# A change to a kernel

A Trainium2 kernel in Tile. Each change is traced through the code before it is run; then its result is given, and at the end why.

## The inputs

From the reference program:

~~~python
D_MODEL = 1024
BATCH = 1
SEQ = 1024
DEPTH = 2
CONV_WIDTH_MIX = D_MODEL // 2
CONV_GROUPS = 8
CONV_K = 3
DIFF_HEADS = 4
DIFF_HEAD_DIM = 64
DIFF_WIDTH = DIFF_HEADS * 2 * DIFF_HEAD_DIM
IN_WIDTH = 3 * CONV_WIDTH_MIX + 3 * DIFF_WIDTH
SPLITS = [CONV_WIDTH_MIX, 2 * CONV_WIDTH_MIX, 3 * CONV_WIDTH_MIX,
          3 * CONV_WIDTH_MIX + DIFF_WIDTH, 3 * CONV_WIDTH_MIX + 2 * DIFF_WIDTH]
Q_BLOCK = 128
ROPE_THETA = 10000.0
SUBLN_EPS = 1e-5
RWKV_HEAD = 64
RWKV_HEADS = D_MODEL // RWKV_HEAD
LORA_DECAY = 64
LORA_AAA = 64
LORA_MV = 32
LORA_GATE = 160
GN_EPS = 64e-5
D_FF = 2816
FFN_CONV_K = 3
DN_ALPHA = (2 * DEPTH) ** 0.25
DN_BETA = (8 * DEPTH) ** -0.25
LN_EPS = 1e-5
N_EVEN = (DEPTH + 1) // 2
N_ODD = DEPTH // 2
kernel_name = 'hybrid_shortconv_diffattn_rwkv7_deepnorm'
~~~

The reference program's inputs, by name, type and shape:

~~~text
x: float32 [1, 1024, 1024]
ev_w_in: float32 [1, 1024, 3072]
ev_conv_w: float32 [1, 3, 512]
ev_lam_q1: float32 [1, 64]
ev_lam_k1: float32 [1, 64]
ev_lam_q2: float32 [1, 64]
ev_lam_k2: float32 [1, 64]
ev_subln_g: float32 [1, 128]
ev_w_out: float32 [1, 1024, 1024]
rw_mix: float32 [1, 6, 1024]
rw_w_r: float32 [1, 1024, 1024]
rw_w_k: float32 [1, 1024, 1024]
rw_w_v: float32 [1, 1024, 1024]
rw_w_o: float32 [1, 1024, 1024]
rw_w0: float32 [1, 1024]
rw_w1: float32 [1, 1024, 64]
rw_w2: float32 [1, 64, 1024]
rw_a0: float32 [1, 1024]
rw_a1: float32 [1, 1024, 64]
rw_a2: float32 [1, 64, 1024]
rw_g1: float32 [1, 1024, 160]
rw_g2: float32 [1, 160, 1024]
rw_k_k: float32 [1, 1024]
rw_k_a: float32 [1, 1024]
rw_r_k: float32 [1, 16, 64]
rw_gn_g: float32 [1, 1024]
rw_gn_b: float32 [1, 1024]
rw_v0: float32 [0, 1024]
rw_v1: float32 [0, 1024, 32]
rw_v2: float32 [0, 32, 1024]
ffn_w_up: float32 [2, 1024, 5632]
ffn_conv_w: float32 [2, 3, 5632]
ffn_conv_b: float32 [2, 5632]
ffn_w_down: float32 [2, 2816, 1024]
ln1_g: float32 [2, 1024]
ln1_b: float32 [2, 1024]
ln2_g: float32 [2, 1024]
ln2_b: float32 [2, 1024]
~~~

## The kernel

This version passes the check below. Parts that the changes do not touch are left out, as marked.

~~~python
import math
from contextlib import ExitStack
import numpy as np
import concourse.bass as bass
import concourse.tile as tile
from concourse import mybir
from concourse._compat import with_exitstack
F32 = mybir.dt.float32
F32R = mybir.dt.float32r
AF = mybir.ActivationFunctionType
ALU = mybir.AluOpType
AX = mybir.AxisListType
P = 128
T = 1024
D = 1024
KT = D // P
FF = 2816
NC = FF // P
ALPHA = 4.0 ** 0.25
LN_EPS = 1e-5
GN_EPS = 64e-5
SUB_EPS = 1e-5
LAM_INIT = 0.8 - 0.6 * math.exp(-0.0)
DECAY_C = math.exp(-0.5)
NEG = -1.0e30
AHEAD = 1500
# ... lines 27 to 36 left out
NPAR = _n
class Kern:
    def __init__(self, ctx, tc, ins, out):
        self.ctx, self.tc, self.nc = ctx, tc, tc.nc
        self.ins, self.out = ins, out
        nc = self.nc
        self.uid = 0
        self.pu = ctx.enter_context(tc.tile_pool(name="pu", bufs=40))
        self.pw = ctx.enter_context(tc.tile_pool(name="pw", bufs=6))
        self.pr = ctx.enter_context(tc.tile_pool(name="pr", bufs=2))
        self.ph = ctx.enter_context(tc.tile_pool(name="ph", bufs=2))
        self.ps = ctx.enter_context(tc.tile_pool(name="ps", bufs=4))
        self.pc = ctx.enter_context(tc.tile_pool(name="pc", bufs=1))
        self.pA = ctx.enter_context(tc.tile_pool(name="pA", bufs=2, space=bass.MemoryType.PSUM))
        self.pB = ctx.enter_context(tc.tile_pool(name="pB", bufs=4, space=bass.MemoryType.PSUM))
        self.pd = ctx.enter_context(tc.tile_pool(name="pd", bufs=1, space=bass.MemoryType.DRAM))
        self.par = self.pc.tile([P, NPAR], F32, name="par")
        nc.sync.dma_start(self.par, ins["par"])
        self.ident = self.pc.tile([P, P], F32, name="ident")
        nc.sync.dma_start(self.ident, ins["ident"])
        self.mhalf = self.pc.tile([P, 16], F32, name="mhalf")
        nc.vector.memset(self.mhalf, -0.5)
    def nm(self, s):
        self.uid += 1
        return f"{s}_{self.uid}"
    def U(self, s="u", dt=F32, shape=(P, 1024)):
        return self.pu.tile(list(shape), dt, tag="u", name=self.nm(s))
    def W(self, s="w", dt=F32R):
        return self.pw.tile([P, 1024], dt, tag="w", name=self.nm(s))
    def RAW(self, s="raw"):
        return self.pr.tile([P, 1024], F32, tag="raw", name=self.nm(s))
    def H(self, s="h"):
        return self.ph.tile([P, 512], F32, tag="h", name=self.nm(s))
    def S(self, w, s="s", tag=None, bufs=None):
        kw = {"bufs": bufs} if bufs else {}
        return self.ps.tile([P, w], F32, tag=tag or f"s{w}", name=self.nm(s), **kw)
    def A(self, s="psA"):
        return self.pA.tile([P, 1024], F32, tag="A", name=self.nm(s))
    def B(self, s="psB"):
        return self.pB.tile([P, 512], F32, tag="B", name=self.nm(s))
    def pc_(self, name, i=0):
        o, w = _cols[name]
        return self.par[:, o + i:o + i + 1]
    def split(self, raw, hi, lo):
        self.nc.scalar.copy(hi, raw)
        self.nc.vector.tensor_sub(lo, raw, hi.bitcast(F32))
    def load_split(self, src, alloc, s="w"):
        raw = self.RAW()
        self.nc.sync.dma_start(raw, src)
        hi, lo = alloc(s + "h", F32R), alloc(s + "l", F32R)
        self.split(raw, hi, lo)
        return hi, lo
    def mm3(self, ps, ah, al, bh, bl, first, last):
        nc = self.nc
        nc.tensor.matmul(ps, ah, bh, start=first, stop=False)
        nc.tensor.matmul(ps, ah, bl, start=False, stop=False)
        nc.tensor.matmul(ps, al, bh, start=False, stop=last)
    def split_half(self, src, s="x"):
        t = self.U(s, F32R)
        self.nc.scalar.copy(t[:, :512], src)
        self.nc.vector.tensor_sub(t[:, 512:], src, t[:, :512].bitcast(F32))
        return t
    def col_tile(self, ps, wh, wl, xs, h):
        for kt in range(KT):
            ks = slice(kt * P, kt * P + P)
            x = xs[h][kt]
            self.mm3(ps, wh[:, ks], wl[:, ks], x[:, :512], x[:, 512:], kt == 0, kt == KT - 1)
# ... lines 104 to 114 left out
    def ln_norm(self, r):
        mv, rs = self.ln_stats(r)
        self.nc.vector.tensor_scalar(r, r, mv[:, 0:1], rs, ALU.subtract, ALU.mult)
        return r
    def bc_row(self, src_row, scale=None):
        t = self.U("bc")
        self.nc.sync.dma_start(t, src_row.broadcast_to([P, D]))
        if scale is not None:
            self.nc.gpsimd.tensor_scalar(t, t, scale, 0.0, ALU.mult, ALU.add)
        return t
    def ln_affine(self, dst, z, gbc, bbc, eng):
        eng.tensor_tensor(dst, z, gbc, op=ALU.mult)
        eng.tensor_tensor(dst, dst, bbc, op=ALU.add)
    def to_channels(self, zs, half, gname, bname, xs=None, xf=None):
        nc = self.nc
        hs = slice(half * 512, half * 512 + 512)
        for kt in range(KT):
            ps = self.B("tp")
            for j in range(4):
                nc.tensor.transpose(ps[:, j * P:j * P + P], zs[j][:, kt * P:kt * P + P], self.ident)
            dst = xf[kt][:, hs] if xf is not None else self.H("xfull")
            nc.scalar.activation(dst, ps, AF.Identity, bias=self.pc_(bname, kt), scale=self.pc_(gname, kt))
            if xs is not None:
                x = self.U("x", F32R)
                nc.vector.tensor_copy(x[:, :512], dst)
                nc.vector.tensor_sub(x[:, 512:], dst, x[:, :512].bitcast(F32))
                xs[half].append(x)
    def ffn(self, l, xs, acc, tail):
        nc = self.nc
        wup, wdn = self.ins["wup"], self.ins["wdn"]
        groups = [list(range(2 * i, 2 * i + 2)) for i in range(9)] + [[18, 19, 20, 21]]
        bname, wname = f"f{l}b", f"f{l}w"
        for gi, grp in enumerate(groups):
            gt, wd = [], []
            for c in grp:
                wd.append(self.load_split(wdn[l, c], self.U, "wd"))
                cv = []
                for part in range(2):
                    ct = part * NC + c
                    wh, wl = self.load_split(wup[l, ct], self.W, "wu")
                    ps = self.A("up")
                    for h in range(2):
                        self.col_tile(ps[:, h * 512:h * 512 + 512], wh, wl, xs, h)
                    cc = self.U("cv")
                    nc.scalar.activation(cc, ps, AF.Identity, bias=self.pc_(bname, ct), scale=self.pc_(wname, 88 + ct))
                    nc.vector.scalar_tensor_tensor(cc[:, 1:], ps[:, :T - 1], self.pc_(wname, 44 + ct), cc[:, 1:], ALU.mult, ALU.add)
                    nc.vector.scalar_tensor_tensor(cc[:, 2:], ps[:, :T - 2], self.pc_(wname, ct), cc[:, 2:], ALU.mult, ALU.add)
                    if part == 0:
                        nc.scalar.activation(cc, cc, AF.Silu)
                    cv.append(cc)
                nc.vector.tensor_mul(cv[1], cv[0], cv[1])
                gh, gl = self.U("gh", F32R), self.U("gl", F32R)
                self.split(cv[1], gh, gl)
                gt.append((gh, gl))
            last = gi == len(groups) - 1
            n = len(grp)
            for t in range(8):
                tsl = slice(t * P, t * P + P)
                for dh in range(2):
                    ds_ = slice(dh * 512, dh * 512 + 512)
                    ps = self.B("dn")
                    for i in range(n):
                        self.mm3(ps, gt[i][0][:, tsl], gt[i][1][:, tsl], wd[i][0][:, ds_], wd[i][1][:, ds_], i == 0, i == n - 1)
                    nc.vector.tensor_add(acc[t][:, ds_], acc[t][:, ds_], ps)
                if last:
                    tail(t, acc[t])
    def make_tail(self, gi, bi, row, mode):
        nc = self.nc
        res = {"acc": [], "z": []}
        if mode == "out":
            res["g"], res["b"] = self.bc_row(row[0]), self.bc_row(row[1])
        else:
            res["g"], res["b"] = self.bc_row(row[0], ALPHA), self.bc_row(row[1], ALPHA)
        def tail(t, r):
            z = self.ln_norm(r)
            if mode == "out":
                o = self.U("o")
                self.ln_affine(o, z, res["g"], res["b"], nc.vector if t >= 5 else nc.gpsimd)
                nc.sync.dma_start(self.out[t * P:t * P + P, :], o)
                return
            if t == 0:
                if mode == "hl":
                    res["xs"] = [[], []]
                else:
                    res["xf"] = [self.U("xf") for _ in range(KT)]
            res["z"].append(z)
            an = self.U("acc")
            self.ln_affine(an, z, res["g"], res["b"], nc.gpsimd)
            if mode == "f32":
                nc.sync.dma_start(res["spill"][t], an)
            else:
                res["acc"].append(an)
            if t % 4 == 3:
                zs = res["z"][t - 3:t + 1]
                self.to_channels(zs, t // 4, gi, bi, res.get("xs"), res.get("xf"))
        return tail, res
    def out_proj(self, w, yhl, resid, tail):
        nc = self.nc
        ws = [self.load_split(w[kt], self.W if kt < 3 else self.U, "wo") for kt in range(KT)]
        for t in range(8):
            r = self.U("res")
            nc.sync.dma_start(r, resid[t])
            for dh in range(2):
                ds_ = slice(dh * 512, dh * 512 + 512)
                ps = self.B("op")
                for kt in range(KT):
                    yh, yl = yhl(kt, t)
                    self.mm3(ps, yh, yl, ws[kt][0][:, ds_], ws[kt][1][:, ds_], kt == 0, kt == KT - 1)
                tail(t, r, dh, ps)
    def mixer0(self):
        nc, ins = self.nc, self.ins
        xs = [[], []]
        for kt in range(KT):
            raw = self.RAW()
            nc.sync.dma_start(raw, ins["xT"][kt])
            for h in range(2):
                xs[h].append(self.split_half(raw[:, h * 512:h * 512 + 512]))
        cosT = self.U("cos")
        sinT = self.U("sin")
        mneg = self.pc.tile([P, P], F32, tag="sq", name="mneg")
        ones = self.pc.tile([P, 1], F32, name="ones")
# ... lines 236 to 239 left out
        subg = self.pc.tile([P, 1], F32, name="subg")
        nc.gpsimd.tensor_scalar(subg, self.pc_("subg"), 1.0 - LAM_INIT, 0.0, ALU.mult, ALU.add)
        lamt = self.H("lam")
        lamv = lamt[:, 0:256].rearrange("p (a b) -> p a b", b=64)
        nc.sync.dma_start(lamv, ins["lam"].broadcast_to([P, 4, 64]))
        lam = self.pc.tile([P, 4], F32, name="lam")
# ... lines 246 to 256 left out
        def proj_half(w, h):
            ps = self.B("pj")
            self.col_tile(ps, w[0], w[1], xs, h)
            return ps
# ... lines 261 to 319 left out
        def softmax_tile(hd, i, ats, sub):
            L = (i + 1) * P
# ... lines 322 to 386 left out
        def seq(*gens):
            for g in gens:
                yield from g
        def run_all(g):
            for _ in g:
                pass
        run_all(seq(qk_unit(0, 0), qk_unit(0, 1), v_unit(0)))
        for hd in range(4):
            if hd < 3:
                fill = seq(qk_unit(hd + 1, 0), qk_unit(hd + 1, 1), v_unit(hd + 1), conv_unit(hd))
            else:
                fill = seq(conv_unit(3))
            attention(hd, lambda: (next(fill, None), next(fill, None)))
            run_all(fill)
        return self.token_operand(ya + yb)
    def token_operand(self, fs):
        ys = [[self.split_half(f[:, h * 512:h * 512 + 512], "y") for f in fs] for h in range(2)]
        def get(kt, t):
            y, o = ys[t // 4][kt], (t % 4) * P
            return y[:, o:o + P], y[:, 512 + o:512 + o + P]
        return get
    def rwkv(self, xf):
        nc, ins = self.nc, self.ins
        pc, pd = self.pc, self.pd
        par = self.par
        mixo = _cols["mix"][0]
        der = pc.tile([P, 80], F32, name="der")
        nc.vector.tensor_scalar(der[:, 0:48], par[:, mixo:mixo + 48], -1.0, 1.0, ALU.mult, ALU.add)
        for i, n in enumerate(("w0", "a0", "ka")):
            o = _cols[n][0]
            nc.vector.tensor_scalar(der[:, 48 + 8 * i:56 + 8 * i], par[:, o:o + 8], 0.5, 0.0, ALU.mult, ALU.add)
        nc.vector.tensor_scalar(der[:, 72:80], der[:, 64:72], -1.0, 1.0, ALU.mult, ALU.add)
        onem = lambda i: der[:, i:i + 1]
        hw0, ha0, hka, omk = (lambda c: der[:, 48 + c:49 + c]), (lambda c: der[:, 56 + c:57 + c]), (lambda c: der[:, 64 + c:65 + c]), (lambda c: der[:, 72 + c:73 + c])
        ind = pc.tile([P, 2], F32, name="ind")
        nc.sync.dma_start(ind, ins["ind"])
        blk = pc.tile([P, P], F32, tag="sq", name="blk")
        nc.sync.dma_start(blk, ins["blk"])
        msk = pc.tile([P, P], F32, name="msk")
        nc.sync.dma_start(msk, ins["msk"])
        gc = pc.tile([P, 2, 2, 2, 16], F32, name="gc")
        gateS = [pd.tile([4, P, T], F32, name=f"gateS{i}") for i in range(2)]
        rTS = [pd.tile([P, T], F32, name=f"rTS{i}") for i in range(8)]
        boS = [pd.tile([P, T], F32, name=f"boS{i}") for i in range(8)]
        xfS = [pd.tile([P, T], F32, name=f"xfS{i}") for i in range(8)]
        for kt in range(KT):
            nc.sync.dma_start(xfS[kt], xf[kt])
        bvS = [pd.tile([4, P, T], F32, name=f"bvS{i}") for i in range(2)]
        vS = [pd.tile([8, P, 512], F32, name=f"vS{i}") for i in range(2)]
        kS = [[pd.tile([4, P, 2, 512], F32, name=f"kS{q}_{i}") for i in range(2)] for q in range(4)]
        def variant(i, kt):
            xm = self.U("xm")
            x = xf[kt]
            if i == 3:
                x = self.U("xf")
                nc.sync.dma_start(x, xfS[kt])
            nc.scalar.activation(xm, x, AF.Identity, scale=onem(i * 8 + kt))
            nc.vector.scalar_tensor_tensor(xm[:, 1:], x[:, :T - 1], self.pc_("mix", i * 8 + kt), xm[:, 1:], ALU.mult, ALU.add)
            return xm
        def lora1(i, js):
            pss = []
            lws = []
            for j in js:
                lw = self.W("lw", F32)
                nc.sync.dma_start(lw, ins["lo1"][j])
                lws.append(lw)
                pss.append(self.A("lo"))
            for kt in range(KT):
                xm = variant(i, kt)
                for lw, ps in zip(lws, pss):
                    for h in range(2):
                        hs = slice(h * 512, h * 512 + 512)
                        nc.tensor.matmul(ps[:, hs], lw[:, kt * P:kt * P + P], xm[:, hs], start=kt == 0, stop=kt == KT - 1)
            return pss
        ga, gb = lora1(5, (2, 3))
        gf = self.U("gf")
        nc.scalar.activation(gf, ga, AF.Tanh, scale=0.5)
        nc.vector.tensor_scalar(gf, gf, 0.5, 0.5, ALU.mult, ALU.add)
        gah, gal = self.U("gah", F32R), self.U("gal", F32R)
        self.split(gf, gah, gal)
        gf2 = self.U("gf2")
        nc.scalar.activation(gf2, gb, AF.Tanh, scale=0.5)
        nc.vector.tensor_scalar(gf2, gf2, 0.5, 0.5, ALU.mult, ALU.add)
        gst, tmp = self.U("gst", F32R), self.U("gtmp", F32R)
        nc.scalar.copy(tmp, gf2)
        nc.scalar.copy(gst, gf2)
        nc.vector.tensor_sub(gst[32:64, :], gf2[32:64, :], tmp[32:64, :].bitcast(F32))
        w2a = self.load_split(ins["lo2"][2], self.W, "g2")
        raw = self.RAW()
        nc.sync.dma_start(raw, ins["lo2"][3])
        w2b, tmp = self.W("g2b"), self.W("g2t")
        nc.scalar.copy(tmp, raw)
        nc.scalar.copy(w2b[0:64, :], raw[0:64, :])
        nc.vector.tensor_sub(w2b[64:96, :], raw[64:96, :], tmp[64:96, :].bitcast(F32))
        for ct in range(8):
            cs = slice(ct * P, ct * P + P)
            ps = self.A("gt")
            for h in range(2):
                hs = slice(h * 512, h * 512 + 512)
                nc.tensor.matmul(ps[:, hs], w2a[0][:, cs], gah[:, hs], start=True, stop=False)
                nc.tensor.matmul(ps[:, hs], w2a[0][:, cs], gal[:, hs], start=False, stop=False)
                nc.tensor.matmul(ps[:, hs], w2a[1][:, cs], gah[:, hs], start=False, stop=False)
                nc.tensor.matmul(ps[:, hs], w2b[0:96, cs], gst[0:96, hs], start=False, stop=True)
            g = self.U("gate")
            nc.scalar.copy(g, ps)
            nc.sync.dma_start(gateS[ct // 4][ct % 4], g)
        def project(i, w, evac):
            xs = [[], []]
            for kt in range(KT):
                xm = variant(i, kt)
                for h in range(2):
                    xs[h].append(self.split_half(xm[:, h * 512:h * 512 + 512], "xv"))
            for ct in range(8):
                wh, wl = self.load_split(w[ct], self.W, "wp")
                ps = self.A("pr")
                for h in range(2):
                    self.col_tile(ps[:, h * 512:h * 512 + 512], wh, wl, xs, h)
                evac(ct, ps)
                yield
        def r_evac(ct, ps):
            f = self.U("rT")
            nc.scalar.copy(f, ps)
            nc.sync.dma_start(rTS[ct], f)
        for _ in project(0, ins["wr"], r_evac):
            pass
        hid = self.U("hidlo", F32R)
        (wps,) = lora1(1, (0,))
        th = self.U("th")
        nc.scalar.activation(th, wps, AF.Tanh)
        whi = self.U("whi", F32R)
        nc.scalar.copy(whi, th)
        nc.vector.tensor_sub(hid[0:64, :], th[0:64, :], whi[0:64, :].bitcast(F32))
        (aps,) = lora1(4, (1,))
        ahi = self.U("ahi", F32R)
        nc.scalar.copy(ahi, aps)
        nc.vector.tensor_sub(hid[64:128, :], aps[64:128, :], ahi[64:128, :].bitcast(F32))
        def lora2_w(j, lo_first):
            raw = self.RAW()
            nc.sync.dma_start(raw, ins["lo2"][j])
            st, tmp = self.U("l2s", F32R), self.U("l2t", F32R)
            hi, lo = (slice(64, 128), slice(0, 64)) if lo_first else (slice(0, 64), slice(64, 128))
            nc.scalar.copy(tmp, raw)
            nc.scalar.copy(st[hi, :], raw[hi, :])
            nc.vector.tensor_sub(st[lo, :], raw[lo, :], tmp[lo, :].bitcast(F32))
            return st
        w2s = lora2_w(0, False)
        a2s = lora2_w(1, True)
        cmask = self.U("cmask")
        nc.sync.dma_start(cmask, ins["cmask"].broadcast_to([P, T]))
        ch = lambda ap: ap.rearrange("p (c s) -> p c s", s=64)
        ch2 = lambda ap: ap.rearrange("p (c a s) -> p c a s", a=2, s=64)
        qac = lambda ap: ap.rearrange("p (q a c s) -> p q a c s", q=2, a=2, s=64)
        qc = lambda ap: ap.rearrange("p (q c s) -> p q c s", q=2, s=64)
        half = lambda h: slice(h * 64, h * 64 + 64)
        def lora2(st, rows, hi, cs):
            pss = []
            for h in range(2):
# ... lines 544 to 549 left out
        def k_evac(ct, psk):
# ... lines 551 to 553 left out
            nc.scalar.activation(sq, kk, AF.Square)
            psa = lora2(a2s, slice(64, 128), ahi, cs)
            ta = self.U("ta")
            for h in range(2):
                nc.scalar.activation(ta[:, h * 512:h * 512 + 512], psa[h], AF.Tanh, scale=0.5, bias=ha0(ct))
            nc.scalar.activation(kp, ta, AF.Identity, scale=hka(ct), bias=omk(ct))
            nc.vector.tensor_mul(kp, kp, psk)
            psw = lora2(w2s, slice(0, 64), whi, cs)
            e1 = self.U("e1")
            e2 = self.U("e2")
            for h in range(2):
                nc.scalar.activation(e1[:, h * 512:h * 512 + 512], psw[h], AF.Tanh, scale=0.5, bias=hw0(ct))
            nc.gpsimd.tensor_scalar(e1, e1, 0.5, 0.5, ALU.mult, ALU.add)
            nc.vector.tensor_tensor_scan(e2, cmask, e1, 0.0, ALU.mult, ALU.add)
            nc.scalar.activation(e1, e2, AF.Exp, scale=-DECAY_C)
            nc.scalar.activation(e2, e2, AF.Exp, scale=DECAY_C)
            for hd in range(2):
                nc.scalar.copy(gc[half(ct % 4 // 2), ct // 4, ct % 2, hd, :], ch(e1)[hd * 64:hd * 64 + 64, :, 63])
            pss = self.B("ss")
            for t in range(8):
                nc.tensor.matmul(pss[:, 2 * t:2 * t + 2], sq[:, t * P:t * P + P], ind, start=True, stop=True)
            rs = self.S(16, "krs")
            nc.vector.tensor_scalar(rs, pss[:, :16], 1e-24, None, ALU.max)
            nc.gpsimd.tensor_tensor(rs, rs, self.mhalf, op=ALU.pow)
            yield
            rx = self.U("rx")
            nc.gpsimd.tensor_scalar(rx.rearrange("p (h o) -> p h o", o=64), rs.rearrange("p (h o) -> p h o", o=1).broadcast_to([P, 16, 64]), 1.0, 0.0, ALU.mult, ALU.add)
            for h in range(2):
                pt = self.B("kb")
                for j in range(4):
                    t = h * 4 + j
                    nc.tensor.transpose(pt[:, j * P:j * P + P], rx[:, t * P:t * P + P], self.ident)
                hs = slice(h * 512, h * 512 + 512)
                nc.vector.tensor_mul(kk[:, hs], kk[:, hs], pt)
            rT = self.U("rT")
            nc.sync.dma_start(rT, rTS[ct])
            ar = [self.U("ar") for _ in range(2)]
            for h in range(2):
                hs = slice(h * 512, h * 512 + 512)
                av, kv, ev = qac(ar[h]), qc(kk[:, hs]), qc(e1[:, hs])
                for q in range(2):
                    nc.vector.scalar_tensor_tensor(av[:, q, 0, :, 1:], kv[:, q, :, 1:], -1.0, ev[:, q, :, :63], ALU.mult, ALU.mult)
                nc.vector.tensor_scalar(av[:, :, 0, :, 0], kv[:, :, :, 0], -1.0, None, ALU.mult)
                nc.vector.tensor_mul(ar[h].rearrange("p (q a s) -> p q a s", q=2, a=2)[:, :, 1, :], rT[:, hs].rearrange("p (q s) -> p q s", q=2), e1[:, hs].rearrange("p (q s) -> p q s", q=2))
            nc.vector.scalar_tensor_tensor(ta, ta, 1.0, kk, ALU.add, ALU.mult)
            bk = [self.U("bk") for _ in range(2)]
            for h in range(2):
# ... lines 601 to 605 left out
            for h in range(2):
                for qq in range(2):
                    q = 2 * h + qq
                    for o, src in ((0, ar[h]), (1, bk[h])):
                        nc.sync.dma_start(kS[q][ct // 4][ct % 4, :, o], src[:, qq * 512:qq * 512 + 512])
            nc.vector.scalar_tensor_tensor(kp, kp, self.pc_("rk", ct), rT, ALU.mult, ALU.mult)
            nc.sync.dma_start(boS[ct], kp)
            yield
        parts = []
        def k_step(ct, psk):
            if parts:
                next(parts[-1])
            parts.append(k_evac(ct, psk))
            next(parts[-1])
        for _ in project(2, ins["wk"], k_step):
            pass
        next(parts[-1])
        def v_evac(ct, ps):
            f = self.U("vT")
            nc.scalar.copy(f, ps)
            bv = self.U("bv")
            nc.sync.dma_start(bv, boS[ct])
            o = self.U("vtok")
            for h in range(2):
                hs = slice(h * 512, h * 512 + 512)
                pt = self.B("vt")
                for j in range(4):
                    nc.tensor.transpose(pt[:, j * P:j * P + P], f[:, (h * 4 + j) * P:(h * 4 + j + 1) * P], self.ident)
                nc.scalar.copy(o[:, hs], pt)
            nc.sync.dma_start(vS[ct // 4][:, :, ct % 4 * P:ct % 4 * P + P].rearrange("t p c -> p t c"), o.rearrange("p (t c) -> p t c", c=P))
            for h in range(2):
                hs = slice(h * 512, h * 512 + 512)
                pt = self.B("bo")
                nc.tensor.matmul(pt, blk, bv[:, hs], start=True, stop=True)
                nc.vector.tensor_mul(bv[:, hs], f[:, hs], pt)
            nc.sync.dma_start(bvS[ct // 4][ct % 4], bv)
        ST = pc.tile([P, 2, 256], F32, name="ST")
        nc.gpsimd.memset(ST, 0.0)
        YS = [[pd.tile([P, 1024], F32, name=f"YS{q}_{i}") for i in range(2)] for q in range(4)]
        mbc = [msk[:, j * 64:j * 64 + 64].rearrange("p (o b t) -> p o b t", o=1, b=1).broadcast_to([P, 2, 2, 64]) for j in range(2)]
        Z = [self.W("z", F32) for _ in range(2)]
        for z in Z:
            nc.gpsimd.memset(z, 0.0)
        def prepare1(q, g, u):
            XS, AR, BKT = [], [], []
            tD = pd.tile([2, 32, 32, 32], F32, name=self.nm("tD"))
# ... lines 652 to 685 left out
            G = self.U("G")
# ... lines 687 to 690 left out
            R = self.W("R", F32)
# ... lines 692 to 706 left out
            tT = pd.tile([2, 32, 16, 2, 32], F32, name=self.nm("tT"))
            tU = pd.tile([32, 32, 32], F32, name=self.nm("tU"))
# ... lines 709 to 713 left out
        def prepare2(q, g, u):
            XS, tT, tU = u["XS"], u["tT"], u["tU"]
            TT = self.U("TT")
# ... lines 717 to 744 left out
            XV = []
            RB = self.U("rb")
# ... lines 747 to 758 left out
        def chunks(work, pump):
            ps_ = self.A("sq")
            po_ = self.B("po")
            at = []
            for w, (i, c) in enumerate(work):
                (q, g), u = units[i], U_[i]
                if c == 0:
                    u["O"] = self.U("O")
                    for s in range(2):
                        nc.scalar.copy(u["XV"][s][half(s), 0:256], ST[half(s), g, :])
                at.append((q, g, u, c, ps_[:, w * 512:w * 512 + 512], po_[:, w * 256:w * 256 + 256]))
            xss = []
            with hot():
                for q, g, u, c, ps, po in at:
                    for n, s, F, o, _ in heads:
                        nc.tensor.matmul(ps[F, n * 64:n * 64 + 64], u["XS"][s][:, o + c * 64:o + c * 64 + 64], u["XV"][s][:, c * 256 + n * 64:c * 256 + n * 64 + 64], start=True, stop=True)
                    xs = self.S(256, "xs")
                    nc.scalar.copy(xs, ps[:, 0:256])
                    xss.append(xs)
            for w, (q, g, u, c, ps, po) in enumerate(at):
                for n, s, F, _, _ in heads:
                    nc.tensor.matmul(po[F, n * 64:n * 64 + 64], u["RB"][F, n * 256 + c * 64:n * 256 + c * 64 + 64], u["XV"][s][F, c * 256 + n * 64:c * 256 + n * 64 + 64], start=w == 0 and n == 0, stop=False)
            pump()
            with hot():
                for (q, g, u, c, ps, po), xs in zip(at, xss):
                    for n, s, F, o, _ in heads:
                        nc.tensor.matmul(ps[F, 256 + n * 64:320 + n * 64], u["TT"][F, o + c * 64:o + c * 64 + 64], xs[F, n * 64:n * 64 + 64], start=True, stop=True)
                    for s in range(2):
                        nc.scalar.copy(u["XV"][s][half(s), c * 256:c * 256 + 256], ps[half(s), 256:512])
            pump()
            with hot():
                for q, g, u, c, ps, po in at:
                    if q == 3 and c == 3:
                        continue
                    for n, s, F, _, o in heads:
                        nc.tensor.matmul(ps[F, n * 64:n * 64 + 64], u["BKT"][s][:, o + c * P:o + c * P + 64], u["XV"][s][:, c * 256 + n * 64:c * 256 + n * 64 + 64], start=True, stop=True)
                    sm = self.S(256, "sm")
                    nc.vector.tensor_add(sm, ps[:, 0:256], ST[:, g, :])
                    gv = lambda F: gc[F, g, :, :, 4 * q + c:4 * q + c + 1].rearrange("p a h o -> p (a h) o").broadcast_to([F.stop - F.start, 4, 64])
                    v4 = lambda ap: ap.rearrange("p (n v) -> p n v", v=64)
                    if c < 3:
                        for s in range(2):
                            F = half(s)
                            nc.vector.tensor_tensor(v4(u["XV"][s][F, c * 256 + 256:c * 256 + 512]), v4(sm[F, :]), gv(F), op=ALU.mult)
                    eng = nc.gpsimd if c < 3 else nc.vector
                    eng.tensor_tensor(v4(ST[:, g, :]), v4(sm), gv(slice(0, P)), op=ALU.mult)
            pump()
            for w, (q, g, u, c, ps, po) in enumerate(at):
                for n, s, F, o, _ in heads:
                    nc.tensor.matmul(po[F, n * 64:n * 64 + 64], u["AR"][s][:, o + c * 64:o + c * 64 + 64], u["XV"][s][:, c * 256 + n * 64:c * 256 + n * 64 + 64], start=False, stop=w == len(at) - 1 and n == 3)
            for q, g, u, c, ps, po in at:
                nc.scalar.copy(u["O"][:, c * 256:c * 256 + 256], po)
            pump()
        def finish(q, g, O):
            bv, gt = self.RAW("bv"), self.RAW("gt")
            for t, src in ((bv, bvS), (gt, gateS)):
                nc.sync.dma_start(t.rearrange("p (i t) -> p i t", i=4), src[g][:, :, q * 256:q * 256 + 256].rearrange("i p t -> p i t"))
            Ov = O.rearrange("p (h v) -> p h v", v=64)
            mu = self.S(16, "gmu")
            nc.vector.tensor_reduce(mu, Ov, axis=AX.X, op=ALU.add)
            nc.vector.tensor_scalar(mu, mu, 1.0 / 64, None, ALU.mult)
            bc = lambda t: t.rearrange("p (h o) -> p h o", o=1).broadcast_to([P, 16, 64])
            nc.gpsimd.tensor_tensor(Ov, Ov, bc(mu), op=ALU.subtract)
            yield
            Y = self.W("Y", F32)
            nc.scalar.activation(Y, O, AF.Square)
            vr = self.S(16, "gvr")
            nc.vector.tensor_reduce(vr, Y.rearrange("p (h v) -> p h v", v=64), axis=AX.X, op=ALU.add)
            nc.vector.tensor_scalar(vr, vr, 1.0 / 64, GN_EPS, ALU.mult, ALU.add)
            nc.gpsimd.tensor_tensor(vr, vr, self.mhalf, op=ALU.pow)
            nc.gpsimd.tensor_tensor(Ov, Ov, bc(vr), op=ALU.mult)
            yield
            for i in range(2):
                pt = self.B("yt")
                for c in range(4):
                    nc.tensor.transpose(pt[:, c * P:c * P + P], O[:, c * 256 + i * P:c * 256 + i * P + P], self.ident)
                for s in range(2):
                    pr = 2 * s + i
                    kt = 4 * g + pr
                    nc.scalar.activation(Y[:, pr * 256:pr * 256 + 256].rearrange("p (c t) -> p c t", t=64), pt.rearrange("p (c s t) -> p c s t", s=2, t=64)[:, :, s, :],
                                         AF.Identity, scale=self.pc_("gng", kt), bias=self.pc_("gnb", kt))
                yield
            nc.gpsimd.tensor_tensor(Y, Y, bv, op=ALU.add)
            nc.gpsimd.tensor_tensor(Y, Y, gt, op=ALU.mult)
            nc.sync.dma_start(YS[q][g], Y)
            yield
        def drain(gen, n=1000, box=None):
            for _ in range(n):
                try:
                    next(gen)
                except StopIteration as e:
                    return e.value
        units = [(q, g) for q in range(4) for g in range(2)]
        n_u = len(units)
        U_ = [{} for _ in range(n_u)]
        none = iter(())
        p1 = lambda i: prepare1(*units[i], U_[i]) if i < n_u else none
        p2 = lambda i: prepare2(*units[i], U_[i]) if i < n_u else none
        def chain(*gens):
            for gen in gens:
                yield from gen
        pre = chain(p1(0), p2(0), p1(1))
        vgen = project(3, ins["wv"], v_evac)
        for ct in range(8):
            drain(vgen, 1)
            drain(pre, 2)
        drain(vgen)
        drain(pre)
        tail = none
        for i in range(n_u + 1):
            g1, g2, tl = p1(i + 2), p2(i + 1), tail
            count = [0]
            def pump():
                p = count[0]
                count[0] += 1
                if p in (0, 4, 5, 6):
                    drain(g2, 1)
                drain(g1, 1)
                if p in (0, 2, 4, 5, 7):
                    drain(tl, 1)
            for h in range(2):
                chunks(([(i - 1, 2 + h)] if i else []) + ([(i, h)] if i < n_u else []), pump)
            drain(tl)
            drain(g2)
            drain(g1)
            tail = finish(*units[i - 1], U_[i - 1]["O"]) if i else none
        drain(tail)
        hl = [[self.load_split(YS[q][g], self.U, "yh") for g in range(2)] for q in range(4)]
        def get(kt, t):
            h, l = hl[t // 2][kt // 4]
            o = (kt % 4) * 256 + (t % 2) * P
            return h[:, o:o + P], l[:, o:o + P]
        return get
def build(tc, ins, out, stop=None):
    with ExitStack() as ctx:
        k = Kern(ctx, tc, ins, out)
        nc = k.nc
        def res_tail(alpha, tail):
            def f(t, r, dh, ps):
                ds_ = slice(dh * 512, dh * 512 + 512)
                nc.vector.scalar_tensor_tensor(r[:, ds_], r[:, ds_], alpha, ps, ALU.mult, ALU.add)
                if dh == 1:
                    tail(t, r)
            return f
        y0 = k.mixer0()
        tail, r0 = k.make_tail("l0g", "l0b", (ins["lng"][0:1, :], ins["lnb"][0:1, :]), "hl")
        x = ins["x"]
        k.out_proj(ins["wout"], y0, [x[t * P:t * P + P, :] for t in range(8)], res_tail(ALPHA, tail))
        if stop == "m0":
            for t in range(8):
                nc.sync.dma_start(out[t * P:t * P + P, :], r0["acc"][t])
            return
        if stop == "f0":
            tail, r1 = k.make_tail("l1g", "l1b", (ins["lng"][1:2, :], ins["lnb"][1:2, :]), "out")
            k.ffn(0, r0["xs"], r0["acc"], tail)
            return
        tail, r1 = k.make_tail("l1g", "l1b", (ins["lng"][1:2, :], ins["lnb"][1:2, :]), "f32")
        r1["spill"] = [k.pd.tile([P, D], F32, name=f"resS{t}") for t in range(8)]
        k.ffn(0, r0["xs"], r0["acc"], tail)
        y1 = k.rwkv(r1["xf"])
        tail, r2 = k.make_tail("l2g", "l2b", (ins["lng"][2:3, :], ins["lnb"][2:3, :]), "hl")
        k.out_proj(ins["wo"], y1, r1["spill"], res_tail(1.0, tail))
        if stop == "m1":
            for t in range(8):
                nc.sync.dma_start(out[t * P:t * P + P, :], r2["acc"][t])
            return
        tail, _ = k.make_tail(None, None, (ins["lng"][3:4, :], ins["lnb"][3:4, :]), "out")
        k.ffn(1, r2["xs"], r2["acc"], tail)
def pack(inputs):
    f = {n: np.asarray(v) for n, v in inputs.items()}
    o = {}
    x = f["x"][0]
    o["x"] = np.ascontiguousarray(x)
    o["xT"] = np.ascontiguousarray(x.T).reshape(KT, P, T)
    def cols(w):
        n = w.shape[1] // P
        return np.ascontiguousarray(w.reshape(KT, P, n, P).transpose(2, 1, 0, 3)).reshape(n, P, KT * P)
    o["win"] = cols(f["ev_w_in"][0])
    o["wout"] = np.ascontiguousarray(f["ev_w_out"][0]).reshape(KT, P, D)
    o["wup"] = np.stack([cols(f["ffn_w_up"][l]) for l in range(2)])
    o["wdn"] = np.ascontiguousarray(f["ffn_w_down"]).reshape(2, NC, P, D)
    for n, s in (("wr", "rw_w_r"), ("wk", "rw_w_k"), ("wv", "rw_w_v")):
        o[n] = cols(f[s][0])
    o["wo"] = np.ascontiguousarray(f["rw_w_o"][0]).reshape(KT, P, D)
    def lo1(w, reps):
        w = np.concatenate([w] * reps, axis=1)
        w = np.concatenate([w, w[:, :P - w.shape[1]]], axis=1) if w.shape[1] < P else w
        return np.ascontiguousarray(w.reshape(KT, P, P).transpose(1, 0, 2)).reshape(P, KT * P)
# ... lines 947 to 965 left out
    lng = np.stack([f["ln1_g"][0], f["ln2_g"][0], f["ln1_g"][1], f["ln2_g"][1]])
    lnb = np.stack([f["ln1_b"][0], f["ln2_b"][0], f["ln1_b"][1], f["ln2_b"][1]])
# ... lines 968 to 980 left out
    i = np.arange(P)
    o["mneg"] = np.where(i[None, :] <= i[:, None], 0.0, NEG).astype(np.float32)
    o["ind"] = (i[:, None] // 64 == np.arange(2)[None, :]).astype(np.float32)
    o["blk"] = (i[:, None] // 64 == i[None, :] // 64).astype(np.float32)
    s_, t_ = i[:, None] % 64, i[None, :] % 64
    o["msk"] = np.where(i[None, :] < 64, s_ < t_, s_ <= t_).astype(np.float32)
    o["cmask"] = (np.arange(T)[None, :] % 64 != 0).astype(np.float32)
    return {n: np.ascontiguousarray(v) for n, v in o.items()}
def kernel(**inputs):
    import concourse.bacc as bacc
    from concourse.bass_utils import run_bass_kernel_spmd
    arrays = pack(inputs)
    nc = bacc.Bacc("TRN2", target_bir_lowering=False, num_devices=1)
    ins = {n: nc.dram_tensor(n, a.shape, mybir.dt.from_np(a.dtype), kind="ExternalInput").ap() for n, a in arrays.items()}
    out = nc.dram_tensor("out", (T, D), F32, kind="ExternalOutput").ap()
    with tile.TileContext(nc) as tc:
        build(tc, ins, out)
    r = run_bass_kernel_spmd(nc, [arrays], core_ids=[0])
    return r.results[0]["out"].reshape(1, T, D)
~~~

## The check

Each version is built for the chip and then run in the instruction-level simulator with its race detector on. The run must end, and the outputs must be finite and agree with the reference within bounds. A version can fail by a data race, a semaphore race, a deadlock, NaN or inf, wrong values, a read of memory that it has not written, or a refusal by the build. The simulator fills memory that was never written with NaN and refuses most reads of bytes that still belong to an earlier tile. Tile gives a tile its slot at its first write; tiles of one tag take their slots in the order in which the code first writes them, while other ready work may be reordered; a deadlock over slots is found when the kernel is built. The race detector takes semaphore waits and drains, with what follows from them, as order. Queue order serves between TensorE's matmuls and transposes, except in the row-tile case below; on another engine it does not order a compute instruction's write after an earlier compute instruction's read, whatever the distance. It also counts as data races, when nothing orders them, two engines on one PSUM bank and 32-partition quadrant, reads included; two matmuls from different row tiles of one tiling mode into one bank and quadrant; and two Pool instructions in which different Q7 cores both read or both write the same 16 partitions, the cores being counted from each operand's start partition. A wait on an engine's compute instruction covers its earlier compute instructions. Most reads of SBUF or PSUM bytes last written under another tensor's name are refused, padding included.

## Change 1, to the kernel above

~~~diff
--- before.py
+++ after.py
@@ -1,3 +1,4 @@
+import itertools
 import math
 from contextlib import ExitStack
 import numpy as np
@@ -208,9 +209,10 @@
                 zs = res["z"][t - 3:t + 1]
                 self.to_channels(zs, t // 4, gi, bi, res.get("xs"), res.get("xf"))
         return tail, res
-    def out_proj(self, w, yhl, resid, tail):
+    def out_proj(self, w, yhl, resid, tail, in_w=3):
         nc = self.nc
-        ws = [self.load_split(w[kt], self.W if kt < 3 else self.U, "wo") for kt in range(KT)]
+        ws = [self.load_split(w[kt], self.W if kt < in_w else self.U, "wo") for kt in range(KT)]
+        yield
         for t in range(8):
             r = self.U("res")
             nc.sync.dma_start(r, resid[t])
@@ -221,6 +223,7 @@
                     yh, yl = yhl(kt, t)
                     self.mm3(ps, yh, yl, ws[kt][0][:, ds_], ws[kt][1][:, ds_], kt == 0, kt == KT - 1)
                 tail(t, r, dh, ps)
+            yield
     def mixer0(self):
         nc, ins = self.nc, self.ins
         xs = [[], []]
@@ -405,7 +408,7 @@
             y, o = ys[t // 4][kt], (t % 4) * P
             return y[:, o:o + P], y[:, 512 + o:512 + o + P]
         return get
-    def rwkv(self, xf):
+    def rwkv(self, xf, then):
         nc, ins = self.nc, self.ins
         pc, pd = self.pc, self.pd
         par = self.par
@@ -434,43 +437,108 @@
         bvS = [pd.tile([4, P, T], F32, name=f"bvS{i}") for i in range(2)]
         vS = [pd.tile([8, P, 512], F32, name=f"vS{i}") for i in range(2)]
         kS = [[pd.tile([4, P, 2, 512], F32, name=f"kS{q}_{i}") for i in range(2)] for q in range(4)]
-        def variant(i, kt):
+        def variant(i, kt, x=None, h=None, eng=None):
             xm = self.U("xm")
-            x = xf[kt]
-            if i == 3:
-                x = self.U("xf")
-                nc.sync.dma_start(x, xfS[kt])
-            nc.scalar.activation(xm, x, AF.Identity, scale=onem(i * 8 + kt))
-            nc.vector.scalar_tensor_tensor(xm[:, 1:], x[:, :T - 1], self.pc_("mix", i * 8 + kt), xm[:, 1:], ALU.mult, ALU.add)
+            x = xf[kt] if x is None else x
+            o, n = (0, T) if h is None else (h * 512, 512)
+            nc.scalar.activation(xm[:, :n], x[:, o:o + n], AF.Identity, scale=onem(i * 8 + kt))
+            f = 0 if o else 1
+            (eng or nc.vector).scalar_tensor_tensor(xm[:, f:n], x[:, o + f - 1:o + n - 1], self.pc_("mix", i * 8 + kt), xm[:, f:n], ALU.mult, ALU.add)
             return xm
-        def lora1(i, js):
-            pss = []
-            lws = []
-            for j in js:
-                lw = self.W("lw", F32)
-                nc.sync.dma_start(lw, ins["lo1"][j])
-                lws.append(lw)
-                pss.append(self.A("lo"))
-            for kt in range(KT):
-                xm = variant(i, kt)
-                for lw, ps in zip(lws, pss):
-                    for h in range(2):
-                        hs = slice(h * 512, h * 512 + 512)
-                        nc.tensor.matmul(ps[:, hs], lw[:, kt * P:kt * P + P], xm[:, hs], start=kt == 0, stop=kt == KT - 1)
+        def ahead(items, make, n=2):
+            made = []
+            for j in range(len(items) + n):
+                if j < len(items):
+                    made.append(make(items[j]))
+                if j >= n:
+                    yield items[j - n], made[j - n]
+        def split2(src):
+            t = self.U("xv", F32R)
+            nc.vector.tensor_copy(t[:, :512], src)
+            nc.vector.tensor_sub(t[:, 512:], src, t[:, :512].bitcast(F32))
+            return t
+        def spread(i, src=None):
+            xs = [[], []]
+            def make(kt):
+                x = None
+                if src is not None:
+                    x = self.U("xf")
+                    nc.sync.dma_start(x, src[kt])
+                return variant(i, kt, x, eng=nc.gpsimd)
+            for kt, xm in ahead(range(KT), make):
+                for h in range(2):
+                    xs[h].append(split2(xm[:, h * 512:h * 512 + 512]))
+                yield
+            return xs
+        def lora1(steps):
+            lws, pss = {}, {}
+            for i, js in steps:
+                for j in js:
+                    lws[j] = self.W("lw", F32)
+                    nc.sync.dma_start(lws[j], ins["lo1"][j])
+                    pss[j] = [self.B("lo") for _ in range(2)]
+            yield
+            for kt, xms in ahead(range(KT), lambda kt: [variant(i, kt) for i, _ in steps]):
+                for (i, js), xm in zip(steps, xms):
+                    for j in js:
+                        for h in range(2):
+                            nc.tensor.matmul(pss[j][h], lws[j][:, kt * P:kt * P + P], xm[:, h * 512:h * 512 + 512], start=kt == 0, stop=kt == KT - 1)
+                yield
             return pss
-        ga, gb = lora1(5, (2, 3))
-        gf = self.U("gf")
-        nc.scalar.activation(gf, ga, AF.Tanh, scale=0.5)
-        nc.vector.tensor_scalar(gf, gf, 0.5, 0.5, ALU.mult, ALU.add)
-        gah, gal = self.U("gah", F32R), self.U("gal", F32R)
-        self.split(gf, gah, gal)
-        gf2 = self.U("gf2")
-        nc.scalar.activation(gf2, gb, AF.Tanh, scale=0.5)
-        nc.vector.tensor_scalar(gf2, gf2, 0.5, 0.5, ALU.mult, ALU.add)
-        gst, tmp = self.U("gst", F32R), self.U("gtmp", F32R)
-        nc.scalar.copy(tmp, gf2)
-        nc.scalar.copy(gst, gf2)
-        nc.vector.tensor_sub(gst[32:64, :], gf2[32:64, :], tmp[32:64, :].bitcast(F32))
+        hid = self.U("hidlo", F32R)
+        whi, ahi = self.U("whi", F32R), self.U("ahi", F32R)
+        gah, gal, gst = self.U("gah", F32R), self.U("gal", F32R), self.U("gst", F32R)
+        def loras():
+            pss = yield from lora1([(5, (2, 3))])
+            gf, gf2, tmp = self.U("gf"), self.U("gf2"), self.U("gtmp", F32R)
+            for j, g in ((2, gf), (3, gf2)):
+                for h in range(2):
+                    nc.scalar.activation(g[:, h * 512:h * 512 + 512], pss[j][h], AF.Tanh, scale=0.5)
+                nc.vector.tensor_scalar(g, g, 0.5, 0.5, ALU.mult, ALU.add)
+            self.split(gf, gah, gal)
+            nc.vector.tensor_copy(tmp, gf2)
+            nc.vector.tensor_copy(gst, gf2)
+            nc.vector.tensor_sub(gst[32:64, :], gf2[32:64, :], tmp[32:64, :].bitcast(F32))
+            yield
+            pss = yield from lora1([(1, (0,)), (4, (1,))])
+            th = self.U("th")
+            for h in range(2):
+                hs = slice(h * 512, h * 512 + 512)
+                nc.scalar.activation(th[:, hs], pss[0][h], AF.Tanh)
+                nc.scalar.copy(ahi[:, hs], pss[1][h])
+                nc.vector.tensor_sub(hid[64:128, hs], pss[1][h][64:128, :], ahi[64:128, hs].bitcast(F32))
+            nc.vector.tensor_copy(whi, th)
+            nc.vector.tensor_sub(hid[0:64, :], th[0:64, :], whi[0:64, :].bitcast(F32))
+        def project(xs, w, evac):
+            for ct in range(8):
+                wh, wl = self.load_split(w[ct], self.W, "wp")
+                ps = self.A("pr")
+                for h in range(2):
+                    self.col_tile(ps[:, h * 512:h * 512 + 512], wh, wl, xs, h)
+                    if h == 0:
+                        yield
+                evac(ct, ps)
+                yield
+        def drain(gen, n=1000):
+            for _ in range(n):
+                try:
+                    next(gen)
+                except StopIteration as e:
+                    return e.value
+        def r_evac(ct, ps):
+            f = self.U("rT")
+            nc.scalar.copy(f, ps)
+            nc.sync.dma_start(rTS[ct], f)
+        xs = [[], []]
+        for h in range(2):
+            for kt, xm in ahead(range(KT), lambda kt: variant(0, kt, h=h, eng=nc.gpsimd)):
+                xs[h].append(split2(xm[:, :512]))
+        lo = loras()
+        for _ in project(xs, ins["wr"], r_evac):
+            drain(lo, 1)
+            drain(lo, 1)
+        drain(lo)
+        xs = drain(spread(2))
         w2a = self.load_split(ins["lo2"][2], self.W, "g2")
         raw = self.RAW()
         nc.sync.dma_start(raw, ins["lo2"][3])
@@ -490,36 +558,6 @@
             g = self.U("gate")
             nc.scalar.copy(g, ps)
             nc.sync.dma_start(gateS[ct // 4][ct % 4], g)
-        def project(i, w, evac):
-            xs = [[], []]
-            for kt in range(KT):
-                xm = variant(i, kt)
-                for h in range(2):
-                    xs[h].append(self.split_half(xm[:, h * 512:h * 512 + 512], "xv"))
-            for ct in range(8):
-                wh, wl = self.load_split(w[ct], self.W, "wp")
-                ps = self.A("pr")
-                for h in range(2):
-                    self.col_tile(ps[:, h * 512:h * 512 + 512], wh, wl, xs, h)
-                evac(ct, ps)
-                yield
-        def r_evac(ct, ps):
-            f = self.U("rT")
-            nc.scalar.copy(f, ps)
-            nc.sync.dma_start(rTS[ct], f)
-        for _ in project(0, ins["wr"], r_evac):
-            pass
-        hid = self.U("hidlo", F32R)
-        (wps,) = lora1(1, (0,))
-        th = self.U("th")
-        nc.scalar.activation(th, wps, AF.Tanh)
-        whi = self.U("whi", F32R)
-        nc.scalar.copy(whi, th)
-        nc.vector.tensor_sub(hid[0:64, :], th[0:64, :], whi[0:64, :].bitcast(F32))
-        (aps,) = lora1(4, (1,))
-        ahi = self.U("ahi", F32R)
-        nc.scalar.copy(ahi, aps)
-        nc.vector.tensor_sub(hid[64:128, :], aps[64:128, :], ahi[64:128, :].bitcast(F32))
         def lora2_w(j, lo_first):
             raw = self.RAW()
             nc.sync.dma_start(raw, ins["lo2"][j])
@@ -569,15 +607,16 @@
             nc.scalar.activation(e2, e2, AF.Exp, scale=DECAY_C)
             for hd in range(2):
                 nc.scalar.copy(gc[half(ct % 4 // 2), ct // 4, ct % 2, hd, :], ch(e1)[hd * 64:hd * 64 + 64, :, 63])
+            yield
             pss = self.B("ss")
             for t in range(8):
                 nc.tensor.matmul(pss[:, 2 * t:2 * t + 2], sq[:, t * P:t * P + P], ind, start=True, stop=True)
             rs = self.S(16, "krs")
             nc.vector.tensor_scalar(rs, pss[:, :16], 1e-24, None, ALU.max)
             nc.gpsimd.tensor_tensor(rs, rs, self.mhalf, op=ALU.pow)
-            yield
             rx = self.U("rx")
             nc.gpsimd.tensor_scalar(rx.rearrange("p (h o) -> p h o", o=64), rs.rearrange("p (h o) -> p h o", o=1).broadcast_to([P, 16, 64]), 1.0, 0.0, ALU.mult, ALU.add)
+            yield
             for h in range(2):
                 pt = self.B("kb")
                 for j in range(4):
@@ -610,16 +649,18 @@
                         nc.sync.dma_start(kS[q][ct // 4][ct % 4, :, o], src[:, qq * 512:qq * 512 + 512])
             nc.vector.scalar_tensor_tensor(kp, kp, self.pc_("rk", ct), rT, ALU.mult, ALU.mult)
             nc.sync.dma_start(boS[ct], kp)
-            yield
-        parts = []
+        parts, xv = [], []
         def k_step(ct, psk):
+            if ct == 7:
+                xv.append(drain(spread(3, xfS)))
             if parts:
-                next(parts[-1])
+                drain(parts[-1])
             parts.append(k_evac(ct, psk))
-            next(parts[-1])
-        for _ in project(2, ins["wk"], k_step):
-            pass
-        next(parts[-1])
+            drain(parts[-1], 1)
+        for j, _ in enumerate(project(xs, ins["wk"], k_step)):
+            if j % 2 == 0 and parts:
+                drain(parts[-1], 1)
+        drain(parts[-1])
         def v_evac(ct, ps):
             f = self.U("vT")
             nc.scalar.copy(f, ps)
@@ -842,12 +883,6 @@
             nc.gpsimd.tensor_tensor(Y, Y, gt, op=ALU.mult)
             nc.sync.dma_start(YS[q][g], Y)
             yield
-        def drain(gen, n=1000, box=None):
-            for _ in range(n):
-                try:
-                    next(gen)
-                except StopIteration as e:
-                    return e.value
         units = [(q, g) for q in range(4) for g in range(2)]
         n_u = len(units)
         U_ = [{} for _ in range(n_u)]
@@ -857,13 +892,25 @@
         def chain(*gens):
             for gen in gens:
                 yield from gen
-        pre = chain(p1(0), p2(0), p1(1))
-        vgen = project(3, ins["wv"], v_evac)
+        second = p2(0)
+        pre = chain(p1(0), itertools.islice(second, 3), p1(1), second)
+        vgen = project(xv[0], ins["wv"], v_evac)
         for ct in range(8):
             drain(vgen, 1)
             drain(pre, 2)
+            drain(vgen, 1)
+            drain(pre, 1)
         drain(vgen)
         drain(pre)
+        hl = {}
+        def get(kt, t):
+            q, g = t // 2, kt // 4
+            if (q, g) not in hl:
+                hl[q, g] = self.load_split(YS[q][g], self.U, "yh")
+            h, l = hl[q, g]
+            o = (kt % 4) * 256 + (t % 2) * P
+            return h[:, o:o + P], l[:, o:o + P]
+        after = then(get)
         tail = none
         for i in range(n_u + 1):
             g1, g2, tl = p1(i + 2), p2(i + 1), tail
@@ -876,19 +923,21 @@
                 drain(g1, 1)
                 if p in (0, 2, 4, 5, 7):
                     drain(tl, 1)
+                if i == n_u and p == 4:
+                    drain(after, 1)
             for h in range(2):
                 chunks(([(i - 1, 2 + h)] if i else []) + ([(i, h)] if i < n_u else []), pump)
+                if i == n_u - 1 and h == 0:
+                    drain(after, 1)
             drain(tl)
             drain(g2)
             drain(g1)
             tail = finish(*units[i - 1], U_[i - 1]["O"]) if i else none
+        for _ in range(5):
+            drain(tail, 1)
+            drain(after, 1)
         drain(tail)
-        hl = [[self.load_split(YS[q][g], self.U, "yh") for g in range(2)] for q in range(4)]
-        def get(kt, t):
-            h, l = hl[t // 2][kt // 4]
-            o = (kt % 4) * 256 + (t % 2) * P
-            return h[:, o:o + P], l[:, o:o + P]
-        return get
+        drain(after)
 def build(tc, ins, out, stop=None):
     with ExitStack() as ctx:
         k = Kern(ctx, tc, ins, out)
@@ -903,7 +952,8 @@
         y0 = k.mixer0()
         tail, r0 = k.make_tail("l0g", "l0b", (ins["lng"][0:1, :], ins["lnb"][0:1, :]), "hl")
         x = ins["x"]
-        k.out_proj(ins["wout"], y0, [x[t * P:t * P + P, :] for t in range(8)], res_tail(ALPHA, tail))
+        for _ in k.out_proj(ins["wout"], y0, [x[t * P:t * P + P, :] for t in range(8)], res_tail(ALPHA, tail)):
+            pass
         if stop == "m0":
             for t in range(8):
                 nc.sync.dma_start(out[t * P:t * P + P, :], r0["acc"][t])
@@ -915,9 +965,12 @@
         tail, r1 = k.make_tail("l1g", "l1b", (ins["lng"][1:2, :], ins["lnb"][1:2, :]), "f32")
         r1["spill"] = [k.pd.tile([P, D], F32, name=f"resS{t}") for t in range(8)]
         k.ffn(0, r0["xs"], r0["acc"], tail)
-        y1 = k.rwkv(r1["xf"])
-        tail, r2 = k.make_tail("l2g", "l2b", (ins["lng"][2:3, :], ins["lnb"][2:3, :]), "hl")
-        k.out_proj(ins["wo"], y1, r1["spill"], res_tail(1.0, tail))
+        r2 = {}
+        def mix_out(get):
+            tail, res = k.make_tail("l2g", "l2b", (ins["lng"][2:3, :], ins["lnb"][2:3, :]), "hl")
+            yield from k.out_proj(ins["wo"], get, r1["spill"], res_tail(1.0, tail), in_w=0)
+            r2.update(res)
+        k.rwkv(r1["xf"], mix_out)
         if stop == "m1":
             for t in range(8):
                 nc.sync.dma_start(out[t * P:t * P + P, :], r2["acc"][t])
~~~

### Trace

1. Hunks in order.
 - `itertools` import.
 - `out_proj` becomes a generator with `in_w`; tags "w", "u", "raw", "B".
 - `rwkv` takes `then`; `xf`.
 - `variant` gets `x`, `h`, `eng`; `ahead`, `split2`, `spread` are new, on tag "u".
 - `lora1` uses four `B` tiles in place of two `A`; `loras` writes `gah, gal, gst, whi, ahi, hid`.
 - `project` takes ready `xs` and yields twice per `ct`; `drain` moves up.
 - `k_evac` yields move; `k_step` builds the value operand at `ct == 7`.
 - `pre` is split with `islice`; `hl` is filled lazily in `get`.
 - `after` is pumped inside the last units and between the steps of the last `finish`.
 - `build` wraps `out_proj` in `mix_out` with `in_w=0`.

2. `variant` indices. With `h=0`: `o=0, n=512, f=1`, writing `xm[:, 1:512]` from `x[:, 0:511]`. With `h=1`: `o=512, f=0`, writing `xm[:, 0:512]` from `x[:, 511:1023]`, which carries the shift over the seam. With `h=None`: `f=1, n=1024`, as before. The Pool form has only SBUF operands, so the ban on PSUM for GpSimd in the Trainium skill's PSUM page is not touched. `split2(xm[:, :512])` reads only written columns.

3. `ahead` on `range(8)` with `n=2`: `j=0,1` make only; `j=2` yields item 0; `j=9` yields item 7. All eight are used once and in order. `spread` returns `xs` through StopIteration, which `drain` hands back.

4. `lora1` banks. `pss[j] = [self.B("lo") for _ in range(2)]` for two `j` takes four B tiles, the whole pool, while `project` uses A. Does one group's start clear another's bits? Each B tile is `[P, 512]` F32, 2 KiB, one bank, and `start=kt == 0` is issued once per bank. The groups are apart. The second `lora1` takes its four only after the Tanh reads of the first, and those reads need no new B tile. `lo` has 19 yields against 32 drains, so it ends within the first projection, and `drain(lo)` follows. The row writes `hid[64:128]` and `hid[0:64]` together cover `hid`. The subtract with `pss[1][h]` has one PSUM input.

5. Tag "u" around the projections, in code order: `xf` 8 + operand 16 + two-step `xm` 6 + `gah, gal, gst` 3 + `rT` gives about 34 of 40. During `spread(2)`: 8 + 16 + 3 + 6 = 33. At `ct == 7`, the old operand's last matmuls were already issued before `evac`; the new operand is 16, beside six constants and the pending `k_evac` state, partly left out. `xfS` is written at the head of `rwkv`, so the reload reads written bytes.

6. `k_step` order: `j=2` runs segment two for `ct=0`, and `k_step(1)` drains the remainder before appending. The last is drained after the loop, so `boS` and `kS` are all written before the value phase. The inner lines of `prepare1` and `prepare2` are left out, so which segment reads `vS`, and how many slots a unit holds, cannot be judged here.

7. First `drain(after, 1)`: `i=7`, after `h=0`. It writes two `bc` tiles and loads sixteen `wo` tiles through `RAW`. Pool "pr" has `bufs=2`. `finish` opens with `bv, gt = self.RAW("bv"), self.RAW("gt")` and reads them last in its fifth segment. Segments of `finish(5)` run at `p` in (0, 2, 4, 5, 7), so after `p=3` two have run and both raw slots are held. Can the wait resolve? The remaining segments need B tiles for `yt`, and no raw or u tile. No B tile has been created by `after` up to here. Other ready work may overtake the blocked loads, so `finish(5)` completes and frees raw. The chunks of units 6 and 7 still to come need S, A and B tiles only, so u slots free up too. This place closes.

8. Second drain: `if i == n_u and p == 4`. Here `i=8`, and the sole work is unit 7's chunks 2 and 3. `tail` is `finish` of unit 6. By `p=4`: segment 1 at `p=0` wrote `bv` and `gt`, both raw slots; segment 2 ran at `p=2`; segment 3 at `p=4` wrote the `yt` tile for `i=0`. Then `after` runs `t=0`.
 - `get(0, 0)` finds `(0, 0)` absent, so `hl[q, g] = self.load_split(YS[q][g], self.U, "yh")` runs, whose `raw = self.RAW()` needs one of the two slots.
 - `ps = self.B("op")` is first written by `self.mm3(ps, yh, yl, ...)`, whose first matmul reads that `yh`.
 - At `p=5`, segment 4 of `finish` makes `pt = self.B("yt")` for its second transpose group.
 - At `p=7`, segment 5 does `tensor_tensor(Y, Y, bv, ...)` and `tensor_tensor(Y, Y, gt, ...)`, the last reads of the raw tiles.

9. Can reordering save it as in step 7? The second `yt` and `op` share tag "B", and tiles of one tag are first written in code order, so `yt` must come after `op`. `op` waits for `yh`; `yh` waits for the split from raw; raw waits for the release of `bv` or `gt`. That release waits for segment 5, which needs `Y` filled from the second `yt`, since the activations write `Y[:, pr * 256:...]` from `pt` and `Y` is then read whole. The second `yt` waits behind `op`. The ring is closed: op → yh → raw → bv/gt → Y → yt → op. Spare B slots do not matter, because the order in the tag binds, not the count. Nothing frees a raw slot earlier: `bv` and `gt` have no reader before segment 5.

10. The final loop repeats it: `drain(tail, 1)` lets `finish(7)` take both raw slots, and `t=1` needs only cached `hl`. On the second trip `t=2` calls `get` with `q=1`, loads through `RAW`, and makes its `op` before segment 3's `yt`. Same ring. As for data order, `YS[3][1]` is written in trip five, and `t=6` reads it after `drain(tail)`, so values would be sound had it run.

11. Weighing. The index changes, banks and lazy reads close. Space in "u" cannot be formed exactly. The ring of step 9 rests on printed lines alone (`bufs=2` of "pr", the segments of `finish`, the pump positions) and holds on every schedule that keeps tag order. The forecast is a slot deadlock found when the kernel is built, first at the pump `p == 4` of the last round.

Verdict before the run: it deadlocks (chance of passing: 6 in 100).

### Result

The version was refused by the build.

~~~text
ValueError: I-8649: Engine Pool is invalid for TensorScalarPtr instruction. Must be DVE. A scalar_tensor_tensor runs only on the Vector engine (DVE), and the compiler refuses the program. Use nc.vector.scalar_tensor_tensor
  line 534, in rwkv: for kt, xm in ahead(range(KT), lambda kt: variant(0, kt, h=h, eng=nc.gpsimd)):
  line 452, in ahead: made.append(make(items[j]))
  line 534, in <lambda>: for kt, xm in ahead(range(KT), lambda kt: variant(0, kt, h=h, eng=nc.gpsimd)):
  line 446, in variant: (eng or nc.vector).scalar_tensor_tensor(xm[:, f:n], x[:, o + f - 1:o + n - 1], self.pc_("mix", i * 8 + kt), xm[:, f:n], ALU.mult, ALU.add)
~~~

## Trying a fix

The message says that Pool cannot run `scalar_tensor_tensor`, only the Vector engine can. Change 1 brought this in with `(eng or nc.vector).scalar_tensor_tensor(...)` in `variant`. Its first caller with `eng=nc.gpsimd` is the operand for `wr`; `spread` passes the same engine and would stop next. Step 2 checked only that the operands lie in SBUF. The repair puts this instruction on `nc.vector`, so the `eng` argument goes at every printed place. The refusal also hides the slot ring of steps 8 to 10, which holds. The projection's raw loads must come outside the span between a `finish`'s first and last segments. Token tile 0 therefore moves to `p == 7`, after segment five of that `finish`, and the operands of q 1 and 2 are loaded before the last `finish` takes both raw slots.

~~~diff
--- before.py
+++ after.py
@@ -438,5 +438,5 @@
         vS = [pd.tile([8, P, 512], F32, name=f"vS{i}") for i in range(2)]
         kS = [[pd.tile([4, P, 2, 512], F32, name=f"kS{q}_{i}") for i in range(2)] for q in range(4)]
-        def variant(i, kt, x=None, h=None, eng=None):
+        def variant(i, kt, x=None, h=None):
             xm = self.U("xm")
             x = xf[kt] if x is None else x
@@ -444,5 +444,5 @@
             nc.scalar.activation(xm[:, :n], x[:, o:o + n], AF.Identity, scale=onem(i * 8 + kt))
             f = 0 if o else 1
-            (eng or nc.vector).scalar_tensor_tensor(xm[:, f:n], x[:, o + f - 1:o + n - 1], self.pc_("mix", i * 8 + kt), xm[:, f:n], ALU.mult, ALU.add)
+            nc.vector.scalar_tensor_tensor(xm[:, f:n], x[:, o + f - 1:o + n - 1], self.pc_("mix", i * 8 + kt), xm[:, f:n], ALU.mult, ALU.add)
             return xm
         def ahead(items, make, n=2):
@@ -465,5 +465,5 @@
                     x = self.U("xf")
                     nc.sync.dma_start(x, src[kt])
-                return variant(i, kt, x, eng=nc.gpsimd)
+                return variant(i, kt, x)
             for kt, xm in ahead(range(KT), make):
                 for h in range(2):
@@ -532,5 +532,5 @@
         xs = [[], []]
         for h in range(2):
-            for kt, xm in ahead(range(KT), lambda kt: variant(0, kt, h=h, eng=nc.gpsimd)):
+            for kt, xm in ahead(range(KT), lambda kt: variant(0, kt, h=h)):
                 xs[h].append(split2(xm[:, :512]))
         lo = loras()
@@ -924,5 +924,5 @@
                 if p in (0, 2, 4, 5, 7):
                     drain(tl, 1)
-                if i == n_u and p == 4:
+                if i == n_u and p == 7:
                     drain(after, 1)
             for h in range(2):
@@ -934,4 +934,7 @@
             drain(g1)
             tail = finish(*units[i - 1], U_[i - 1]["O"]) if i else none
+        for t in (2, 4):
+            for kt in (0, 4):
+                get(kt, t)
         for _ in range(5):
             drain(tail, 1)
~~~

No Pool `scalar_tensor_tensor` is left in the printed lines. Raw loads for q 0 to 2 now stand between the two last calls of `finish`, and tiles 1 to 5 use loaded operands, so no `op` waits for `bv` or `gt`. Early loading raises tag "u": 18 for rows and weights, 8 operands, one `O`, 8 token tiles and 8 `x` come to at most about 39 of 40. Left-out segments of `prepare1` and `prepare2` remain the main risk. Chance of passing: 66 in 100.

The patched version passed the check.

The run confirms the patched version in the check; it was not run on a chip. The engine hunks cure the refusal. No hunk was tested alone, so the slot ring was never shown.

The patch gives up the Pool's share and token tile 0 between segments. A tag for `bv` and `gt` alone would open the ring at another place; it was not tried.

"18", "8", "one", "8" and "8" sum to 43; 39 needs q 1's four freed. "no `op` waits for `bv` or `gt`" is false: tile 0's waits for segment five of `finish(6)`, and tile 6's for that of `finish(7)`. "must come outside the span" is too strict: the `wo` loads of the first `drain(after, 1)` still stand inside the span of `finish(5)`, and no B tile that its later segments need waits for them.

## Why change 1 failed

The rule that decides the case is one of engine and instruction: a `scalar_tensor_tensor` may be issued on `nc.vector` and not on `nc.gpsimd`. It comes from the build's message. Shapes, memory and order play no part in it, since every operand lies in SBUF and the slices are in range. Before the change `variant` called `nc.vector` directly, and that protected these lines.

On a chip. The build refuses this version, so no program exists and nothing reaches a chip.

The trace in hindsight. Step 2 went wrong. It took up the Pool form of `variant`, asked only whether an operand lay in PSUM, and assumed that GpSimd offers the instruction. The printed code held a warning: every `scalar_tensor_tensor` printed before the change is on `nc.vector`, while `nc.gpsimd` gets `tensor_scalar`, `tensor_tensor` and `memset`. That usage proves no rule, but it marked an instruction new to that engine whose legality was unchecked.

Step 11 ranked the slot ring first. Tile schedules on leaving the context, after `rwkv` has issued its instructions, so a refused instruction comes earlier.

The ring of steps 8 to 10 fits the printed `bufs=2` and the pump positions, but no run showed it. The patched version moves the loads out of it and changes the engine in the same run, so its pass does not show whether the ring would have stopped the build. Step 4's count of 19 yields against 32 drains holds.

To carry over. When a change moves an existing instruction to another engine, check that this engine accepts that very instruction, beyond whether it can reach the operands' memory. Rank a refusal at issue ahead of a slot deadlock, which appears only at scheduling.
